# Hybrid attention, linear-recurrence and feed-forward layers over 512 tokens

A Trainium2 kernel in Tile, and a series of changes to it. Each change is traced through the code, then its result is given.

`block1` runs a sparse-attention branch and a recurrent branch and merges them into `xT`; `block2` then runs two layers, each with `mix` (differential, grouped-query, neighbourhood and latent attention, four heads each) and feed-forward passes. Weights and activations are split into a float32r high part and a remainder, so TensorE multiplies both and accumulates in PSUM banks, while ScalarE and VectorE evacuate the banks and, with GpSimd, normalise and form softmax. In `mix`, a loop over `i` emits `soft` of one head, `prep` of the next and `pv` of the previous one, and `fill.pump` steps the projections of later groups in between. Tiles come from pools whose tags rotate over `bufs` slots. The framework records every tile access, derives the semaphores from it, and releases a slot when all accesses of its tile are done.

## The inputs

The reference program's inputs, by name, type and shape:

~~~text
x: float32 [1, 512, 1024]
norm1_g: float32 [1, 1024]
w_in: float32 [1, 1024, 6704]
q_norm_g: float32 [1, 64]
k_norm_g: float32 [1, 3, 64]
cmp_pos_k: float32 [1, 32, 64]
cmp_w1_k: float32 [1, 32, 64, 256]
cmp_b1_k: float32 [1, 256]
cmp_w2_k: float32 [1, 256, 64]
cmp_b2_k: float32 [1, 64]
cmp_pos_v: float32 [1, 32, 64]
cmp_w1_v: float32 [1, 32, 64, 256]
cmp_b1_v: float32 [1, 256]
cmp_w2_v: float32 [1, 256, 64]
cmp_b2_v: float32 [1, 64]
conv_w: float32 [1, 4, 1, 1024]
conv_b: float32 [1, 1024]
lru_wa: float32 [1, 16, 64, 64]
lru_ba: float32 [1, 1024]
lru_wi: float32 [1, 16, 64, 64]
lru_bi: float32 [1, 1024]
lru_lambda: float32 [1, 1024]
w_o_attn: float32 [1, 1024, 1024]
w_o_lru: float32 [1, 1024, 1024]
w_out: float32 [1, 1024, 1024]
norm2_g: float32 [1, 1024]
w_gate: float32 [1, 1024, 2816]
w_up: float32 [1, 1024, 2816]
w_down: float32 [1, 2816, 1024]
ffn1_norm_2: float32 [2, 1024]
ffn1_w_gate_2: float32 [2, 1024, 2816]
ffn1_w_up_2: float32 [2, 1024, 2816]
ffn1_w_down_2: float32 [2, 2816, 1024]
mix_norm_2: float32 [2, 1024]
w_in_2: float32 [2, 1024, 2464]
na_q_norm_2: float32 [2, 64]
na_k_norm_2: float32 [2, 64]
na_rpb_2: float32 [2, 4, 15, 31]
na_beta_2: float32 [2, 256]
mla_q_lat_norm_2: float32 [2, 256]
mla_w_uq_2: float32 [2, 256, 384]
mla_kv_lat_norm_2: float32 [2, 128]
mla_w_ukv_2: float32 [2, 128, 512]
mla_q_norm_2: float32 [2, 96]
mla_k_norm_2: float32 [2, 96]
mla_beta_2: float32 [2, 256]
diff_q_norm_2: float32 [2, 32]
diff_k_norm_2: float32 [2, 32]
diff_lambda_2: float32 [2, 4, 32]
diff_subln_2: float32 [2, 64]
gqa_q_norm_2: float32 [2, 64]
gqa_k_norm_2: float32 [2, 64]
gqa_beta_2: float32 [2, 256]
w_out_2: float32 [2, 1024, 1024]
ffn2_norm_2: float32 [2, 1024]
ffn2_w_gate_2: float32 [2, 1024, 2816]
ffn2_w_up_2: float32 [2, 1024, 2816]
ffn2_w_down_2: float32 [2, 2816, 1024]
final_norm_2: float32 [2, 1024]
t5_bias_2: float32 [32, 4]
~~~

## The kernel

This version passes the check below. Parts that the changes do not touch are left out, as marked.

~~~python
import math
from contextlib import ExitStack
import concourse.bass as bass
import concourse.tile as tile
from concourse import mybir
FT = mybir.dt.float32
FR = mybir.dt.float32r
AF = mybir.ActivationFunctionType
OP = mybir.AluOpType
AX = mybir.AxisListType.X
PSUM = bass.MemoryType.PSUM
DRAM = bass.MemoryType.DRAM
EPS = 1e-6
BIG = 1e30
T = 512
COLS = {}
ROWS = {}
def _layout():
    n = 0
    for name, w in [("norm1", 8), ("norm2", 8), ("conv_w", 32), ("conv_b", 8), ("lru_ba", 8), ("lru_bi", 8),
                    ("lam", 8), ("ffn1", 16), ("mix", 16), ("ffn2", 16), ("final", 16), ("na_beta", 4),
                    ("mla_beta", 4), ("gqa_beta", 4), ("qlat", 4), ("kvlat", 2), ("subln", 2)]:
        COLS[name] = n
        n += w
    COLS["_n"] = n
    n = 0
    for name, w in [("gq", 64), ("gk", 192), ("b1k", 256), ("b1v", 256), ("b2k", 64), ("b2v", 64)]:
        ROWS[name] = n
        n += w
    ROWS["_1"] = n
    n = 0
    for name, w in [("naq", 64), ("nak", 64), ("mq", 96), ("mk", 96), ("dq", 32), ("dk", 32), ("gqq", 64),
                    ("gqk", 64), ("dl", 128)]:
        ROWS[name] = n
        n += w
    ROWS["_2"] = n
_layout()
RATE = [2] * 5 + [1.5] * 5 + [1] * 7
def pick(w, m):
    return w[0][:, m * 128:m * 128 + 128], w[1][:, m * 128:m * 128 + 128]
def whole(gen):
    while True:
        try:
            next(gen)
        except StopIteration as e:
            return e.value
class Fill:
    def __init__(self):
        self.todo = []
    def add(self, *gens):
        self.todo += gens
    def pump(self, n=1):
        while n and self.todo:
# ... lines 54 to 56 left out
            except StopIteration:
                self.todo.pop(0)
    def drain(self):
        while self.todo:
            self.pump()
class Kern:
# ... lines 63 to 68 left out
    def weights(self, bufs):
        self.wb = bufs
        return self.tc.tile_pool(name="w", bufs=1)
    def bank(self, tag="mm"):
        return self.ps.tile([128, 512], FT, tag=tag, name="ps_" + tag, bufs=1 if tag in "on" else 2)
# ... lines 74 to 76 left out
    def stream(self, src, K, C):
# ... lines 78 to 81 left out
        for h in range(0, K, st):
            n = min(st, K - h)
            raw = self.wp.tile([128, 1024], FT, tag="raw", name="raw", bufs=2)
            with tc.high_priority(offset=6000):
                nc.sync.dma_start(raw[:, :n * C], src[:, h * C:(h + n) * C])
            for i in range(0, n, sp):
                c = min(sp, n - i) * C
                hi = self.wp.tile([128, 512], FR, tag="hi", name="hi", bufs=self.wb)
                lo = self.wp.tile([128, 512], FR, tag="lo", name="lo", bufs=self.wb)
# ... lines 91 to 99 left out
        return get
    def feat(self, ps, w, ks, mh, ml, start=True, stop=True):
        mm = self.nc.tensor.matmul
        for j, (kw, km) in enumerate(ks):
# ... lines 104 to 108 left out
    def feat2(self, w, ks, mh, ml):
        return whole(self.feat2_(w, ks, mh, ml))
# ... lines 111 to 118 left out
    def tok(self, w, K, C, xh, xl):
        return whole(self.tok_(w, K, C, xh, xl))
# ... lines 121 to 136 left out
    def rstd(self, ss, width, n, tag, bufs=2):
        nc = self.nc
        m = self.sm.tile([128, n], FT, tag=tag + "m", name=tag + "m", bufs=bufs)
        nc.vector.tensor_scalar(m, ss, 1.0 / width, EPS, op0=OP.mult, op1=OP.add)
        r = self.sm.tile([128, n], FT, tag=tag, name=tag, bufs=bufs)
# ... lines 142 to 149 left out
    def bcast(self, r, pool=None, tag="rB", bufs=1):
# ... lines 151 to 155 left out
        rB = (pool or self.rbp).tile([128, T], FT, tag=tag, name=tag, bufs=bufs)
        nc.scalar.copy(rB, ps)
        return rB
    def split(self, hi, lo, src):
        self.nc.scalar.activation(hi, src, AF.Copy)
        self.nc.vector.tensor_sub(lo, src, hi.bitcast(FT))
    def norm_k(self, xk, k, g, xh, xl, acc):
        nc = self.nc
        sq = self.tp.tile([128, T], FT, tag="sq", name="sq", bufs=2)
# ... lines 165 to 174 left out
    def run(self):
        tc, nc, I = self.tc, self.nc, self.I
        with ExitStack() as st:
            self.st = st
            E = st.enter_context
            self.ps = E(tc.tile_pool(name="ps", bufs=1, space=PSUM))
            self.wide, self.turn = False, 0
            self.cp = E(tc.tile_pool(name="consts", bufs=1))
            self.tp = E(tc.tile_pool(name="tmp", bufs=1))
            self.sm = E(tc.tile_pool(name="small", bufs=1))
            self.rbp = E(tc.tile_pool(name="rb", bufs=1))
            self.xp = E(tc.tile_pool(name="xhl", bufs=1))
            cp = self.cp
            self.cols = cp.tile([128, COLS["_n"]], FT, name="cols")
            nc.sync.dma_start(self.cols, I["cols"])
            self.ident = cp.tile([128, 128], FT, name="ident")
            nc.sync.dma_start(self.ident, I["ident"])
            self.ones = cp.tile([128, 1], FT, name="ones")
            nc.vector.memset(self.ones, 1.0)
            self.mhalf = cp.tile([128, 32], FT, name="mhalf")
            nc.vector.memset(self.mhalf, -0.5)
            self.dp = E(tc.tile_pool(name="dram", bufs=1, space=DRAM))
            self.bo2 = cp.tile([128, 2], FT, name="bo2")
            nc.sync.dma_start(self.bo2, I["bo2"])
            self.block1()
            self.block2()
    def skews(self, pa):
        tc, nc, I = self.tc, self.nc, self.I
        self.t5d = self.dp.tile([4, 128, 1024], FT, name="t5d")
        tab = pa.tile([32, 4], FT, name="tab")
        nc.sync.dma_start(tab, I["t5"])
        one = pa.tile([32, 1024], FT, tag="tq", name="one")
        nc.sync.dma_start(one, I["t5_hot"])
        for h in range(4):
            o = pa.tile([128, 1024], FT, tag="Vt", name="t5o", bufs=2)
            for i in range(2):
                ps = self.bank()
                nc.tensor.matmul(ps, tab[:, h:h + 1].to_broadcast([32, 128]), one[:, i * T:i * T + T],
                                 start=True, stop=True)
                nc.scalar.activation(o[:, i * T:i * T + T], ps, AF.Copy, scale=-1.0)
            nc.sync.dma_start(self.t5d[h], o)
    def skews_na(self):
        self.rpd = self.dp.tile([2, 16, 4 * 960], FT, name="rpd")
        for l in range(2):
            src = self.I["rpb"][l].rearrange("h a b -> (h a b)")
            self.nc.sync.dma_start(self.rpd[l], src.partition_broadcast(16))
    def new_x(self):
        xh = self.xp.tile([128, 8, T], FR, tag="xh", name="xh")
        xl = self.xp.tile([128, 8, T], FR, tag="xl", name="xl")
        return xh, xl
    def block1(self):
        tc, nc, I = self.tc, self.nc, self.I
        V, S, G, PE = nc.vector, nc.scalar, nc.gpsimd, nc.tensor
        with tc.tile_pool(name="attnT", bufs=1, side="right") as par, tc.tile_pool(name="yT", bufs=1, side="right") as py, \
                ExitStack() as left:
            attnT = par.tile([128, 8, T], FT, name="attnT")
            yT = py.tile([128, 8, T], FT, name="yT")
            with self.weights(4) as self.wp:
                xh, xl = self.new_x()
                acc = self.new_acc()
                with tc.tile_pool(name="xin", bufs=1) as xp:
                    xk = [xp.tile([128, T], FT, tag="xk", name="xk", bufs=8) for _ in range(8)]
# ... lines 237 to 243 left out
                with tc.tile_pool(name="ph_a", bufs=1) as pa:
# ... lines 245 to 248 left out
            phl = left.enter_context(tc.tile_pool(name="ah", bufs=1))
            ah, al = phl.tile([128, 8, T], FR, name="ah"), phl.tile([128, 8, T], FR, name="al")
            lh, ll = phl.tile([128, 8, T], FR, name="lh"), phl.tile([128, 8, T], FR, name="ll")
# ... lines 252 to 256 left out
        with tc.tile_pool(name="ph_m", bufs=1, side="right") as pm:
            mh, ml = pm.tile([128, 8, T], FR, name="mh"), pm.tile([128, 8, T], FR, name="ml")
            with left_, tc.tile_pool(name="ph_t", bufs=1) as pt:
                self.merge(pt, ah, al, lh, ll, mh, ml)
            px = self.st.enter_context(tc.tile_pool(name="xT", bufs=1))
            self.xT = xT = px.tile([128, 8, T], FT, name="xT")
# ... lines 263 to 268 left out
    def new_acc(self):
        return self.tp.tile([128, T], FT, tag="acc", name="acc", bufs=1)
# ... lines 271 to 274 left out
        def tile_done(k):
            self.norm_k(xT[:, k], k, self.col(gname, g0 + k), xh, xl, acc)
# ... lines 277 to 290 left out
    def merge(self, pm, ah, al, lh, ll, mh, ml):
        nc, I = self.nc, self.I
        V, S, G = nc.vector, nc.scalar, nc.gpsimd
        xh, xl, rB = self.xh, self.xl, self.rB
        ks = [(k, k) for k in range(8)]
        for j in range(4):
            t = [pm.tile([128, 2, T], FT, tag=f"t{br}", name=f"t{br}", bufs=1) for br in range(2)]
# ... lines 298 to 313 left out
    def lru(self, pl, yT):
        tc, nc, I = self.tc, self.nc, self.I
        V, S, G = nc.vector, nc.scalar, nc.gpsimd
        xh, xl, rB = self.xh, self.xl, self.rB
        ks = [(k, k) for k in range(8)]
        c = pl.tile([128, 8, 8], FT, name="spc")
# ... lines 320 to 337 left out
        hb = pl.tile([128, 16], FT, name="hb")
        V.tensor_scalar(hb, self.col("lru_ba", 0, 16), 0.5, None, op0=OP.mult)
        def hot():
            return tc.high_priority(offset=2500)
        def proj(j, t):
            t["j"] = j
            for n, (src, tag) in enumerate((("w_lx", "xb"), ("w_lg", "gz"))):
                w = self.stream(I[src][j], 8, 256)
                if n == 0:
                    xb = t["xb"] = pl.tile([128, 2, 3 + T], FT, tag="xb", name="xb")
                    V.memset(xb[:, :, 0:3], 0.0)
                else:
                    gz = t["gz"] = pl.tile([128, 2, T], FT, tag="gz", name="gz")
                ps = yield from self.feat2_(w, ks, lambda k: xh[:, k], lambda k: xl[:, k])
                for m in range(2):
                    with hot():
                        V.tensor_mul(gz[:, m] if n else xb[:, m, 3:], ps[m], rB)
            raw = pl.tile([128, T], FT, tag="ti", name="bdr")
            nc.sync.dma_start(raw, I["w_bd"][:, j * T:j * T + T])
            t["bd"] = bh, bl = pl.tile([128, T], FR, tag="bdh", name="bdh"), pl.tile([128, T], FR, tag="bdl", name="bdl")
            self.split(bh, bl, raw)
            t["c"] = []
        def conv(t, m):
            f = 2 * t["j"] + m
            xb = t["xb"]
            xc = pl.tile([128, T], FT, tag="xc", name="xc")
            ch, cl = (pl.tile([128, T], FR, tag=n, name=n, bufs=1) for n in ("ch", "cl"))
# ... lines 365 to 370 left out
        def gates(t, m):
            f = 2 * t["j"] + m
            y = yT[:, f]
            if m == 0:
                t["a"] = [self.tp.tile([128, T], FT, tag="sq", name="a", bufs=2) for _ in range(2)]
                t["ti"] = pl.tile([128, 2, T], FT, tag="ti", name="ti")
# ... lines 377 to 400 left out
    def ffn(self, f, half, norm):
        tc, nc, I = self.tc, self.nc, self.I
        V, S, G = nc.vector, nc.scalar, nc.gpsimd
        xh, xl, rB, xT = self.xh, self.xl, self.rB, self.xT
        ks = [(k, k) for k in range(8)]
        with tc.tile_pool(name="ph_f", bufs=1) as pf:
            self.pf = pf
            fh = [pf.tile([128, n, T], FR, name=f"fh{i}") for i, n in enumerate((8, 8, 6))]
            fl = [pf.tile([128, n, T], FR, name=f"fl{i}") for i, n in enumerate((8, 8, 6))]
            for j in range(11):
                wg = self.stream(I["w_g"][f, j], 8, 256)
                wu = self.stream(I["w_u"][f, j], 8, 256)
                z = [pf.tile([128, T], FT, tag="z", name="z", bufs=3) for m in range(2)]
# ... lines 414 to 418 left out
                for m in range(2):
                    k = 2 * j + m
                    u = pf.tile([128, T], FT, tag="u", name="u", bufs=2)
# ... lines 422 to 436 left out
    def block2(self):
        nc, tc, I = self.nc, self.tc, self.I
        V, S, G = nc.vector, nc.scalar, nc.gpsimd
        xT = self.xT
        for l in range(2):
            self.dump(f"xf1_{l}", xT)
            norm = self.norm("ffn2", 8 * l)
            self.wide = False
            with tc.tile_pool(name="ph_x", bufs=1) as px:
                self.mix(px, l, norm)
            self.wide = True
            self.dump(f"xm_{l}", xT)
            self.ffn(2 + 2 * l, 0.5, self.final_norm(l))
            self.dump(f"xo_{l}", xT)
            if l == 0:
                self.ffn(3, 0.5, self.norm("mix", 8))
    def final_norm(self, l):
        nc = self.nc
        V, S, G = nc.vector, nc.scalar, nc.gpsimd
# ... lines 456 to 458 left out
        if not last:
            xh, xl = self.new_x()
            acc2 = []
            gg = self.sm.tile([128, 8], FT, tag="gg", name="gg")
            V.tensor_mul(gg, self.col("final", 8 * l, 8), self.col("ffn1", 8 * l + 8, 8))
        def tile_done(k):
            xk, gf = xT[:, k], self.col("final", 8 * l + k)
            sq = self.tp.tile([128, T], FT, tag="sq", name="sq", bufs=2)
# ... lines 467 to 471 left out
            sq = self.tp.tile([128, T], FT, tag="sq", name="sq", bufs=2)
            if k == 0:
                acc2.append(self.pf.tile([128, T], FT, name="acc2"))
# ... lines 475 to 480 left out
        def finish():
            rf = self.rstd(self.tokred(acc, self.ones, 1), 1024, 4, "rt")
            if not last:
                m = self.sm.tile([128, 4], FT, tag="rt2", name="rt2")
# ... lines 485 to 496 left out
    def mix(self, px, l, norm):
        tc, nc, I = self.tc, self.nc, self.I
        V, S, G, PE = nc.vector, nc.scalar, nc.gpsimd, nc.tensor
        r, xh, xl, ident, xT = self.r, self.xh, self.xl, self.ident, self.xT
        def tl(tag, shape, dt=FT, bufs=1, name=None):
            return px.tile(shape, dt, tag=tag, name=name or tag, bufs=bufs)
        def small(tag, shape, bufs=3):
            return self.sm.tile([128] + shape, FT, tag=tag, name=tag, bufs=bufs)
        def hot():
            return tc.high_priority(offset=2500)
# ... lines 507 to 509 left out
        nc.sync.dma_start(namask, I["namask"])
        def row(name, n):
            return rows[:, ROWS[name]:ROWS[name] + n]
        def proj(src, C, evac):
            w = self.stream(src, 8, C)
            ps = yield from self.tok_(w, 8, C, lambda k: xh[:, k], lambda k: xl[:, k])
            with hot():
                for tb in range(4):
                    evac(tb, ps[tb], r[:, tb:tb + 1])
        def to(dst):
            def evac(tb, ps, rt):
                S.activation(dst[:, tb], ps[:, :dst.shape[-1]], AF.Copy, scale=rt)
            return evac
        def vevac(Vt, ps, rt):
            S.activation(Vt[..., 0:64], ps, AF.Copy, scale=rt)
            V.scalar_tensor_tensor(Vt[..., 64:128], ps, rt, Vt[..., 0:64].bitcast(FT), op0=OP.mult, op1=OP.subtract)
        def v4(ps):
            return ps[:, :256].rearrange("p (h d) -> p h d", d=64)
        def sqp():
            return tl("sqp", [128, T], FT, 2)
        def sums(t, n, d):
            ss = small("hs", [4, n], 4)
            for tb in range(4):
                sv = sqp()[:, :n * d].rearrange("p (h d) -> p h d", d=d)
                G.tensor_tensor(sv, t[:, tb], t[:, tb], op=OP.mult)
                V.tensor_reduce(ss[:, tb], sv, axis=AX, op=OP.add)
            return ss
        def factors(ss, n, d, tag):
            return self.rstd(ss.rearrange("p t n -> p (t n)"), d, 4 * n, tag, 4).rearrange("p (t n) -> p t n", n=n)
        def rope_n(rope, t, tb, n, d):
            a = sqp()[:, :n * d].rearrange("p (h d) -> p h d", d=d)
            G.tensor_tensor(a, t, rope[:, 1, tb, None, :].to_broadcast([128, n, d]), op=OP.mult)
            G.tensor_tensor(t, t, rope[:, 0, tb, None, :].to_broadcast([128, n, d]), op=OP.mult)
            for i in range(0, d, 32):
                for u, v in ((i, i + 16), (i + 16, i)):
                    V.tensor_add(t[:, :, u:u + 16], t[:, :, u:u + 16], a[:, :, v:v + 16])
        def bcm(t, f, n, d):
            V.tensor_mul(t, t, f[:, :, None].to_broadcast([128, n, d]))
        def transp(src):
            ps = self.bank("t")
# ... lines 550 to 553 left out
        def qtile():
            return tl("qT", [128, T], FR, 4)
        def ktile():
            return tl("kT", [128, T], FR, 4)
        def same(a):
            return a
        def as_cb(a):
            return a.rearrange("p (b r c) -> p b r c", b=4, r=8)
        def tok_cb(a):
            return a.rearrange("p (r b c) -> p b r c", r=8, b=4)
        def pair_T(src, hh, of=same, to_=same):
            b = 64 * hh
            q = qtile()
# ... lines 567 to 573 left out
        def ptile():
            return tl("P", [128, T], FT, 8)
# ... lines 576 to 587 left out
        def values(vt):
            def pv(t, kb):
                if kb == 0:
                    t["O"] = self.bank("o")
                O, P = t["O"], t["P"]
# ... lines 593 to 595 left out
                ph, pl = tl("PTh", [128, T], FR, 3), tl("PTl", [128, T], FR, 3)
                self.split(ph, pl, ps)
                PE.matmul(O, vt(kb), ph, start=kb == 0, stop=False)
                PE.matmul(O, vt(kb), pl, start=False, stop=kb == 3)
            return pv
        def finish(y, hh, of=same, to_=same):
            def fin(t):
                O = t["O"]
                oc = tl("PTh", [128, T], FT, 3, name="oc")
                S.copy(oc[0:64], O[64:128])
                b = 64 * (hh % 2)
                V.tensor_add(to_(y()[b:b + 64]), of(O[0:64]), of(oc[0:64]))
            return fin
        def ypair(n=2):
            got = {}
            def y(i):
                if i not in got:
                    got[i] = tl("y", [128, T], FT, 2)
                return got[i]
            return y
        def ysplit(y, g, rb):
            V.scalar_tensor_tensor(y, y, g, rb, op0=OP.mult, op1=OP.mult)
            h, o = tl("yhl", [128, T], FR, 8), tl("yhl", [128, T], FR, 8)
            self.split(h, o, y)
            return h, o
        def ysum(y):
            acc, sq = (self.tp.tile([128, T], FT, tag="sq", name="sq", bufs=2) for _ in range(2))
            S.activation(acc, y(0), AF.Square)
            S.activation(sq, y(1), AF.Square)
            V.tensor_add(acc, acc, sq)
            return self.bcast(self.rstd(self.tokred(acc, self.ones, 1), 256, 4, "ry"))
# ... lines 627 to 649 left out
        def diff():
# ... lines 651 to 667 left out
            q8, k8 = (t.rearrange("p t (h d) -> p t h d", d=32) for t in (q, k))
            def projs():
                yield from proj(w_c[0], 256, to(q))
                rq = factors(sums(q8, 8, 32), 8, 32, "rq2")
                for tb in range(4):
                    bcm(q8[:, tb], rq[:, tb], 8, 32)
                yield from proj(w_c[1], 256, to(k))
                rk = factors(sums(k8, 8, 32), 8, 32, "rk2")
                for tb in range(4):
                    bcm(k8[:, tb], rk[:, tb], 8, 32)
                yield from proj(w_c[2], 256, lambda tb, ps, rt: vevac(Vt[:, tb], v4(ps), rt))
            ys = ypair()
            ones32 = self.ones[:, 0:1, None, None]
            def head(h):
                t = {}
                def prep(j):
                    if j == 0:
                        t["toep"] = tl("g4", [128, 896], FT, 2, name="toep")
                        s = self.t5d[h]
                        nc.sync.dma_start(t["toep"], bass.AP(tensor=s.tensor, offset=s.offset + 127,
                                                             ap=[[1023, 128], [1, 896]]))
                        t["qk"] = []
                    if j % 2 == 0:
                        return
                    i = 2 * h + j // 2
                    rep = tl("rep", [128, 4, 3, 32], FT, 2)
                    G.tensor_tensor(rep, q8[:, :, i, None, :].to_broadcast([128, 4, 3, 32]),
                                    ones32.to_broadcast([128, 4, 3, 32]), op=OP.mult)
                    ps = transp(lambda tb: rep[:, tb].rearrange("p a d -> p (a d)"))
                    qT = qtile()
                    S.activation(qT[:96], ps[:96], AF.Copy)
                    V.tensor_sub(qT[64:96], ps[64:96], qT[64:96].bitcast(FT))
                    rep2 = tl("rep", [128, 4, 3, 32], FT, 2)
                    G.tensor_tensor(rep2, k8[:, :, i, None, :].to_broadcast([128, 4, 3, 32]),
                                    gd[:, None, None, :].to_broadcast([128, 4, 3, 32]), op=OP.mult)
                    ps = transp(lambda tb: rep2[:, tb].rearrange("p a d -> p (a d)"))
                    kT = ktile()
                    S.activation(kT[:96], ps[:96], AF.Copy)
                    V.tensor_sub(kT[32:64], ps[32:64], kT[32:64].bitcast(FT))
                    t["qk"].append((qT, kT))
                def soft(qb):
                    if qb == 0:
                        t["P"] = []
                    st = small("std", [2, 3])
                    pp = []
                    for m in range(2):
                        qT, kT = t["qk"][m]
                        mn, sm, rc = (st[:, m, i:i + 1] for i in range(3))
                        ps = self.bank("s")
                        PE.matmul(ps, qT[:96, qb * 128:qb * 128 + 128], kT[:96], start=True, stop=True)
                        p = tl("P1", [128, T], FT, 2) if m else ptile()
                        V.tensor_tensor_reduce(p, ps, t["toep"][:, 384 - qb * 128:896 - qb * 128], 1.0, 3e38,
                                               op0=OP.add, op1=OP.min, accum_out=mn)
                        S.activation(p, p, AF.Exp, scale=-1.0, bias=mn, accum_out=sm)
                        pp.append(p)
                    V.reciprocal(st[:, :, 2:3], st[:, :, 1:2])
                    G.tensor_scalar(pp[1], pp[1], st[:, 1, 2:3], nlam, op0=OP.mult, op1=OP.mult)
                    V.scalar_tensor_tensor(pp[0], pp[0], st[:, 0, 2:3], pp[1], op0=OP.mult, op1=OP.add)
                    t["P"].append(pp[0])
                pv = values(lambda kb: Vt[:, kb, h])
                return dict(prep=prep, soft=soft, pv=lambda kb: pv(t, kb),
                            fin=lambda: finish(lambda: ys(h // 2), h)(t))
            def tail(pair):
                y = ys(pair)
                sq = self.tp.tile([128, T], FT, tag="sq", name="sq", bufs=2)
                S.activation(sq, y, AF.Square)
                ry = self.rstd(self.tokred(sq, self.bo2, 2), 64, 8, "ry8").rearrange("p (t h) -> p t h", h=2)
                rr = self.tp.tile([128, T], FT, tag="sq", name="rr", bufs=2)
# ... lines 736 to 740 left out
                rb = self.rbp.tile([128, T], FT, tag="rB", name="rY", bufs=1)
                S.copy(rb, ps)
                return ysplit(y, sub, rb)
            return projs(), [head(h) for h in range(4)], tail
        def gqa():
            rope = tl("rope", [128, 2, 4, 64])
            nc.sync.dma_start(rope, I["rope"][:, :, :, 0:64])
            w_d = I["w_d2"][l]
            q, k = tl("tq", [128, 4, 256], FT, 2), tl("tk", [128, 4, 128], FT, 2)
            Vt = tl("Vt2", [128, 4, 2, 128], FR)
            def evac(tb, ps, rt):
                S.activation(k[:, tb], ps[:, 0:128], AF.Copy, scale=rt)
                vevac(Vt[:, tb], ps[:, 128:256].rearrange("p (h d) -> p h d", d=64), rt)
            def post(t, n, g, sc):
                th = t.rearrange("p t (h d) -> p t h d", d=64)
                f = factors(sums(th, n, 64), n, 64, "rq2")
                gb = g[:, None, :].to_broadcast([128, n, 64])
                for tb in range(4):
                    bcm(th[:, tb], f[:, tb], n, 64)
                    V.scalar_tensor_tensor(th[:, tb], th[:, tb], sc, gb, op0=OP.mult, op1=OP.mult)
                    rope_n(rope, th[:, tb], tb, n, 64)
            def projs():
                yield from proj(w_d[1], 256, evac)
                post(k, 2, row("gqk", 64), 0.125)
                yield from proj(w_d[0], 256, to(q))
                post(q, 4, row("gqq", 64), 1.0)
            ys = ypair()
            sh = {}
            def head(h):
                t = {}
                kvh = h // 2
                def prep(j):
                    if h % 2 == 0 and j == 0:
                        kd = tl("rep", [128, 4, 2, 64], FT, 2)
                        G.tensor_tensor(kd, k[:, :, None, kvh * 64:kvh * 64 + 64].to_broadcast([128, 4, 2, 64]),
                                        self.ones[:, 0:1, None, None].to_broadcast([128, 4, 2, 64]), op=OP.mult)
                        sh[kvh] = kpair(transp(lambda tb: kd[:, tb].rearrange("p a d -> p (a d)")))
                    if h % 2 == 0 and j == 1:
                        qs = transp(lambda tb: q[:, tb, kvh * 128:kvh * 128 + 128])
                        sh[kvh, "q"] = [pair_T(qs, hh) for hh in range(2)]
                def soft(qb):
                    ps = self.bank("s")
                    qT = sh[kvh, "q"][h % 2][:, qb * 128:qb * 128 + 128]
                    kh, kl = sh[kvh]
                    PE.matmul(ps, qT, kh, start=True, stop=False)
                    PE.matmul(ps, qT, kl, start=False, stop=True)
                    plain(ps, t, qb)
                pv = values(lambda kb: Vt[:, kb, kvh])
                return dict(prep=prep, soft=soft, pv=lambda kb: pv(t, kb),
                            fin=lambda: finish(lambda: ys(kvh), h)(t))
            return projs(), [head(h) for h in range(4)], lambda: ynorm(ys, self.col("gqa_beta", 2 * l, 2))
        def na():
            w_a = I["w_a2"][l]
            q, k = tl("tq", [128, 4, 256], FT, 2), tl("tk", [128, 4, 256], FT, 2)
            vd = self.dp.tile([T, 512], FT, tag="vd", name="vd", bufs=2)
# ... lines 796 to 801 left out
            def post(t):
                th = t.rearrange("p t (h d) -> p t h d", d=64)
                f = factors(sums(th, 4, 64), 4, 64, "rq2")
                for tb in range(4):
                    bcm(th[:, tb], f[:, tb], 4, 64)
            def projs():
                for i, t in enumerate((q, k)):
                    yield from proj(w_a[i], 256, to(t))
                    post(t)
                yield from proj(w_a[2], 256, evac)
# ... lines 812 to 814 left out
            CB = ((0, 16), (8, 8), (24, 8), (32, 0))
            def head(h):
                t = {}
                def prep(j):
                    if j == 0:
# ... lines 820 to 824 left out
                        E = t["E"] = tl("E", [128, 8, 48])
# ... lines 826 to 838 left out
                def soft(cb):
# ... lines 840 to 844 left out
                    B = tl("P1", [128, 8, 32], FT, 2, name="nab")
# ... lines 846 to 859 left out
                    G.tensor_scalar(p, p, rc, 1.0, op0=OP.mult, op1=OP.mult)
                def pv(j):
                    if j == 0:
                        t["O"] = self.bank("o")
# ... lines 864 to 880 left out
        def mla():
            rope = tl("rope", [128, 2, 4, 32])
            nc.sync.dma_start(rope, I["rope"][:, :, :, 64:96])
            cq, ck = tl("tq", [128, 4, 256], FT, 2), tl("tk", [128, 4, 160], FT, 2)
            kr = ck[:, :, 128:160]
            gmk = tl("gmk", [128, 96])
            v = {}
            def latent(i, src, g):
# ... lines 889 to 891 left out
                h, o = v["lat"][i]
                S.activation(h, ps, AF.Copy, scale=g)
                V.scalar_tensor_tensor(o, ps, g, h.bitcast(FT), op0=OP.mult, op1=OP.subtract)
            def projs():
                yield from proj(I["w_b2k"][l], 160, to(ck))
                V.tensor_scalar(gmk, row("mk", 96), 96 ** -0.5, None, op0=OP.mult)
                rkl = factors(sums(ck[:, :, None, 0:128], 1, 128), 1, 128, "rlk")
                skr = sums(kr[:, :, None, :], 1, 32)
                yield from proj(I["w_b2q"][l], 256, to(cq))
                box = self.xp.tile([128, 8, T], FT, tag="xh", name="box").rearrange("p a b -> p (a b)")
                box2 = self.xp.tile([128, 8, T], FR, tag="xl", name="box2").rearrange("p a b -> p (a b)")
                qm = v["q"] = box[:, :1536].rearrange("p (t h d) -> p t h d", t=4, h=4)
                km = v["k"] = box[:, 1536:3072].rearrange("p (t h d) -> p t h d", t=4, h=4)
                Vt = v["v"] = box2[:, :2048].rearrange("p (t h d) -> p t h d", t=4, h=4)
                lat = v["lat"] = [[box2[:, 2048 + (2 * i + j) * T:2560 + (2 * i + j) * T] for j in range(2)]
                                  for i in range(2)]
                kvl = tl("Vt", [128, 2, T], FR, name="kvl")
                lat.append([kvl[:, j] for j in range(2)])
                latent(2, ck[:, :, 0:128], self.col("kvlat", l))
                rql = factors(sums(cq[:, :, None, :], 1, 256), 1, 256, "rlq")
# ... lines 912 to 914 left out
                for tb in range(4):
                    ps = self.bank()
                    sl = slice(tb * 128, tb * 128 + 128)
                    wh, wl = w(0)
                    PE.matmul(ps, lat[2][0][:, sl], wh, start=True, stop=False)
                    PE.matmul(ps, lat[2][0][:, sl], wl, start=False, stop=False)
                    PE.matmul(ps, lat[2][1][:, sl], wh, start=False, stop=True)
                    pv = ps.rearrange("p (h d) -> p h d", d=128)
                    with hot():
# ... lines 924 to 957 left out
            def head(h):
                t = {}
                def prep(j):
                    if j == 0:
                        t["k"] = kpair(transp(lambda tb: v["k"][:, tb, h]), 96)
                    if j == 2:
                        ps = transp(lambda tb: v["q"][:, tb, h])
                        qh, ql = t["q"] = qtile(), qtile()
                        self.split(qh[:96], ql[:96], ps[:96])
                def soft(qb):
                    (kh, kl), (qh, ql) = t["k"], t["q"]
                    sl = slice(qb * 128, qb * 128 + 128)
                    ps = self.bank("s")
                    PE.matmul(ps, qh[:96, sl], kh[:96], start=True, stop=False)
                    PE.matmul(ps, qh[:96, sl], kl[:96], start=False, stop=False)
                    PE.matmul(ps, ql[:96, sl], kh[:96], start=False, stop=True)
                    plain(ps, t, qb)
                pv = values(lambda kb: v["v"][:, kb, h])
                return dict(prep=prep, soft=soft, pv=lambda kb: pv(t, kb),
                            fin=lambda: finish(lambda: ys(h // 2), h)(t))
            beta = self.col("mla_beta", 2 * l, 2)
            def tail(pair):
                y, g = ys(pair), beta[:, pair:pair + 1]
                h, o = tl("yhl", [128, T], FR, 8), tl("yhl", [128, T], FR, 8)
                S.activation(h, y, AF.Copy, scale=g)
                V.scalar_tensor_tensor(o, y, g, h.bitcast(FT), op0=OP.mult, op1=OP.subtract)
                return h, o
            return projs(), [head(h) for h in range(4)], tail, lambda: ysum(ys)
        Yc, Yb = [], []
        fill = Fill()
        projs, tasks, tail_c = diff()
        whole(projs)
        projs, heads, tail_d = gqa()
        tasks += heads
        fill.add(projs)
        def emit(i, what, *j):
            if 0 <= i < len(tasks):
                tasks[i][what](*j)
        for j in range(4):
            emit(0, "prep", j)
        due = 0
        for i in range(-1, 16):
            if i == 2:
                fill.drain()
                projs, heads, tail_a = na()
                tasks += heads
                fill.add(projs)
            if i == 4:
                projs, heads, tail_b, sum_b = mla()
                tasks += heads
                fill.add(projs)
            if i == 9:
                fill.drain()
                fill.add(wout([(2, Yc), (3, Yd)]))
            if i == 13:
                fill.add(wout([(0, Ya)]))
            for j in range(4):
                emit(i + 1, "soft", j)
                due += RATE[i + 1]
                fill.pump(int(due))
                due -= int(due)
                emit(i + 2, "prep", j)
                emit(i, "pv", j)
            emit(i, "fin")
            if i in (1, 3):
                Yc.append(tail_c(i // 2))
            if i == 7:
                Yd = tail_d()
            if i == 11:
                Ya = tail_a()
            if i in (13, 15):
                Yb.append(tail_b((i - 12) // 2))
        fill.drain()
        rb = sum_b()
        whole(wout([(1, Yb)], rb, last=True))
        norm[1]()
    def nsa(self, pa, attnT, lru):
        tc, nc, I = self.tc, self.nc, self.I
        V, S, G, PE = nc.vector, nc.scalar, nc.gpsimd, nc.tensor
        r, rB, xh, xl, ident = self.r, self.rB, self.xh, self.xl, self.ident
        def tl(tag, shape, dt=FT, bufs=1, name=None):
            return pa.tile(shape, dt, tag=tag, name=name or tag, bufs=bufs)
        def hot():
            return tc.high_priority(offset=2500)
        def load(name, shape, src):
            t = pa.tile(shape, FT, name=name)
            nc.sync.dma_start(t, src)
            return t
        posd = load("posd", [128, 2, 32], I["posd"])
        n = ROWS["b1k"]
        rows = load("rows1", [128, n], I["rows1"][0:n].partition_broadcast(128))
        b1 = tl("alibi", [128, T], FT, 2, name="b1")
        nc.sync.dma_start(b1, I["rows1"][n:n + T].partition_broadcast(128))
        b2 = load("b2", [128, 2, 64], I["rows1"][n + T:n + T + 128].rearrange("(a b) -> a b", b=64).partition_broadcast(128))
        zsel = tl("alibi", [128, 4, 128], FT, 2, name="zsel")
        nc.sync.dma_start(zsel, I["zsel"])
        dist = load("dist", [128, T], I["dist"])
        slopes = load("slopes", [128, 16], I["slopes"])
        rv = load("rv", [128, 4], I["rv"])
        gk = pa.tile([128, 3, 64], FT, name="gk")
        gq = rows[:, ROWS["gq"]:ROWS["gq"] + 64]
        V.scalar_tensor_tensor(gk, rows[:, ROWS["gk"]:ROWS["gk"] + 192].rearrange("p (a d) -> p a d", d=64),
                               -0.125, gq[:, None, :].to_broadcast([128, 3, 64]), op0=OP.mult, op1=OP.mult)
        kch = pa.tile([128, 128], FR, name="kch")
        kcl = pa.tile([128, 128], FR, name="kcl")
        vcr = [pa.tile([128, 128], FR, name=f"vcr{g}") for g in range(4)]
        def cblock():
            return tl("ct", [128, T], FT, 4)
        def compress_in(kv):
# ... lines 1067 to 1069 left out
            for m in range(2):
                c = cblock()
                with hot():
                    V.tensor_mul(c, ps[m], rB)
                ct.append(c)
            return ct
        def compress(kv, ct):
            xb = [tl("Vt", [128, 8, 4, 32], FT, 2, name="xb") for _ in range(2)]
            xbh, xbl = [], []
            with hot():
                for j in range(2):
                    V.memset(xb[j][:, :, :, 31:32], 0.0)
# ... lines 1082 to 1117 left out
            with hot():
                ps = self.bank("t")
                for f in range(2):
                    wh, wl = w2(f)
                    sl = slice(f * 128, f * 128 + 128)
                    PE.matmul(ps[:, :64], hh[:, sl], wh, start=f == 0, stop=False)
                    PE.matmul(ps[:, :64], hh[:, sl], wl, start=False, stop=False)
                    PE.matmul(ps[:, :64], hl[:, sl], wh, start=False, stop=f == 1)
                o = cblock()
                V.tensor_add(o[:, :64], ps[:, :64], b2[:, kv])
                if kv == 0:
                    V.tensor_mul(o[:, 64:128], o[:, :64], o[:, :64])
                    ss = self.sm.tile([128, 1], FT, tag="ss1", name="ss1", bufs=2)
                    V.tensor_reduce(ss, o[:, 64:128], axis=AX, op=OP.add)
                    rc = self.rstd(ss, 64, 1, "rc")
                    for d in range(2):
                        V.scalar_tensor_tensor(o[:, 128 + 64 * d:192 + 64 * d], o[:, :64], rc, gk[:, 0, :],
                                               op0=OP.mult, op1=OP.mult)
                    tps = self.bank("t")
                    PE.transpose(tps[:, :128], o[:, 128:256], ident)
                    self.split(kch, kcl, tps[:, :128])
                else:
                    vh = pa.tile([128, 128], FR, name="vch")
                    self.split(vh[:, :64], vh[:, 64:], o[:, :64])
                    ps = self.bank("t")
                    for g in range(4):
                        PE.matmul(ps[:, g * 128:g * 128 + 128], zsel[:, g], vh.bitcast(FT), start=True, stop=True)
                    for g in range(4):
                        S.activation(vcr[g], ps[:, g * 128:g * 128 + 128], AF.Copy)
        def xk(x):
            return lambda k: x[:, k]
        gt = pa.tile([128, 4, 4, 4, 3], FT, name="gt")
        def gates():
            w = self.stream(I["w_gt"], 8, 48)
            ps = self.bank()
            self.feat(ps[0:48], w, [(k, k) for k in range(8)], xk(xh), xk(xl))
            with hot():
                gs = cblock()
                V.tensor_mul(gs[0:48], ps[0:48], rB[0:48])
# ... lines 1157 to 1184 left out
        def post_q(g, t):
            qv = t["q"].rearrange("p t (h d) -> p (t h) d", d=64)
            ss = self.sm.tile([128, 16], FT, tag="ss16", name="ss16", bufs=2)
# ... lines 1188 to 1194 left out
        def post_k(g, t):
# ... lines 1196 to 1199 left out
            ss = self.sm.tile([128, 8], FT, tag="ss8", name="ss8", bufs=2)
# ... lines 1201 to 1204 left out
        def q_pair(g, t, pair):
# ... lines 1206 to 1208 left out
            for hh in range(2):
                q = tl("qT", [128, T], FR, 6)
                b = hh * 64
                S.activation(q[0:64], tps[b:b + 64], AF.Copy)
                V.tensor_sub(q[64:128], tps[b:b + 64], q[0:64].bitcast(FT))
                t["qT"].append(q)
        def k_branch(g, t, br):
            kd = tl("tkd", [128, 4, 2, 64])
            V.tensor_mul(kd, t["k"][:, :, br, None, :].to_broadcast([128, 4, 2, 64]),
                         gk[:, 1 + br, None, None, :].to_broadcast([128, 4, 2, 64]))
            tps = self.bank("t")
            for tb in range(4):
                PE.transpose(tps[:, tb * 128:tb * 128 + 128], kd[:, tb].rearrange("p a d -> p (a d)"), ident)
            kh, kl = tl("kT", [128, T], FR, 6), tl("kT", [128, T], FR, 6)
            self.split(kh, kl, tps)
            t["kT"].append((kh, kl))
        def cmp_soft(g, t):
            qT = t["qT"]
            cb = cblock()
            nc.sync.dma_start(cb, I["cbias"][g])
            ps = self.bank("s")
            for qb in range(4):
                for hh in range(4):
                    o = (qb * 4 + hh) * 32
                    sl = slice(qb * 128, qb * 128 + 128)
                    PE.matmul(ps[:, o:o + 32], qT[hh][:, sl], kch[:, g * 32:g * 32 + 32], start=True, stop=False)
                    PE.matmul(ps[:, o:o + 32], qT[hh][:, sl], kcl[:, g * 32:g * 32 + 32], start=False, stop=True)
            pcf = t["pc"] = cblock()
            pc = pcf.rearrange("p (a n) -> p a n", n=32)
            V.tensor_add(pcf, ps, cb)
            mn = self.sm.tile([128, 16], FT, tag="mn16", name="mn16", bufs=2)
            V.tensor_reduce(mn, pc, axis=AX, op=OP.min)
            V.tensor_sub(pc, pc, mn[:, :, None].to_broadcast([128, 16, 32]))
            S.activation(pcf, pcf, AF.Exp, scale=-1.0)
            sc = self.sm.tile([128, 16], FT, tag="sc16", name="sc16", bufs=2)
            V.tensor_reduce(sc, pc, axis=AX, op=OP.add)
            V.reciprocal(sc, sc)
            s4 = sc.rearrange("p (a b) -> p a b", b=4)
            V.tensor_mul(s4, s4, t["g"][:, :, :, 0])
            V.tensor_mul(pc, pc, sc[:, :, None].to_broadcast([128, 16, 32]))
        def cmp_T(g, t):
            tps = self.bank("t")
            for qb in range(4):
                PE.transpose(tps[:, qb * 128:qb * 128 + 128], t["pc"][:, qb * 128:qb * 128 + 128], ident)
            t["pT"] = h, o = tl("ct", [128, T], FR, 4, name="pch"), tl("ct", [128, T], FR, 4, name="pcl")
            self.split(h, o, tps)
        def soft(u, qb):
            g, hh, br, t = u
# ... lines 1257 to 1260 left out
            if qb == 0:
                t["P", br] = tl("P", [128, 1280], FT, 2)
                t["st", br] = self.sm.tile([128, 3, 4], FT, tag="st4", name="st4", bufs=3)
            L = qb * 128 + 128
# ... lines 1265 to 1278 left out
        def pv(u, kb):
            g, hh, br, t = u
            if br == 0 and kb == 0:
                O = t["O"] = self.bank("on"[hh % 2])
# ... lines 1283 to 1286 left out
            N = T - kb * 128
# ... lines 1288 to 1294 left out
        def fin(u):
# ... lines 1296 to 1298 left out
            O = t["O"]
# ... lines 1300 to 1353 left out
def host(inputs):
# ... lines 1355 to 1357 left out
    A = {}
    def blocks(w, C):
        K, N = w.shape[0] // 128, w.shape[1]
        return np.ascontiguousarray(w.reshape(K, 128, N // C, C).transpose(2, 1, 0, 3)).reshape(N // C, 128, K * C)
    def c128(v):
        return np.asarray(v).reshape(-1, 128).T
# ... lines 1364 to 1452 left out
    for cb, c0 in enumerate((0, 8, 24, 32)):
# ... lines 1454 to 1456 left out
        nm[:, cb] = np.tile(np.where((kc >= st) & (kc < st + 16), 0, BIG), (8, 1))
# ... lines 1458 to 1475 left out
def kernel(**inputs):
    import numpy as np
    import concourse.bacc as bacc
    from concourse.bass_utils import run_bass_kernel_spmd as run
    arrays = host(inputs)
    nc = bacc.Bacc("TRN2", target_bir_lowering=False, num_devices=1)
    I = {n: nc.dram_tensor("in_" + n, a.shape, mybir.dt.from_np(a.dtype), kind="ExternalInput").ap()
         for n, a in arrays.items()}
    out = nc.dram_tensor("out0", (128, 8, T), FT, kind="ExternalOutput").ap()
    with tile.TileContext(nc, schedule_with_timeline_sim=True) as tc:
        Kern(tc, I, out).run()
    r = run(nc, [{"in_" + n: a for n, a in arrays.items()}], core_ids=[0])
    y = r.results[0]["out0"]
    return np.ascontiguousarray(y.transpose(1, 0, 2).reshape(1024, T).T)[None]
~~~

## The check

Each version is built for the chip and then run in the instruction-level simulator with its race detector on. The run must end, and the outputs must be finite and agree with the reference within bounds. A version can fail by a data race (a PSUM bank conflict among them), a semaphore race, a deadlock, NaN or inf, wrong values, a read of memory that it has not written, or a refusal by the build. The simulator fills memory that was never written with NaN and refuses most reads of bytes that still belong to an earlier tile. Tile gives a tile its slot at its first write; tiles of one tag take their slots in the order in which the code first writes them, while other ready work may be reordered; a deadlock over slots is found when the kernel is built.

## Change 1, to the kernel above

~~~diff
--- before.py
+++ after.py
@@ -1482,7 +1482,7 @@
     I = {n: nc.dram_tensor("in_" + n, a.shape, mybir.dt.from_np(a.dtype), kind="ExternalInput").ap()
          for n, a in arrays.items()}
     out = nc.dram_tensor("out0", (128, 8, T), FT, kind="ExternalOutput").ap()
-    with tile.TileContext(nc, schedule_with_timeline_sim=True) as tc:
+    with tile.TileContext(nc) as tc:
         Kern(tc, I, out).run()
     r = run(nc, [{"in_" + n: a for n, a in arrays.items()}], core_ids=[0])
     y = r.results[0]["out0"]
~~~

This drops `schedule_with_timeline_sim=True` from the `TileContext`, so the instructions are ordered by the default scheduler. Two things are to be checked: whether every rotating tag, such as `raw`, `hi`, `lo` and `P`, still gets a free slot under the new order, and whether the hand-built `bass.AP` read of `t5d` into `toep` stays ordered after the writes made in `skews`.

`raw` is declared with `bufs=2`, `hi` and `lo` with `bufs=self.wb`, and `P` in `mix` with 8. A first write waits until its tag has a free slot, and a release waits for all accesses of the tile. Under either scheduler a tag hands out slots in the code's order of first writes, so running ready work earlier never gives a slot to a tile out of turn. What can finally run is therefore fixed by the recorded accesses and the `bufs` counts, and the diff edits neither. The kernel above completes with that same set, so every slot comes free here too.

Each `nc.sync.dma_start(self.t5d[h], o)` writes 131,072 elements of `t5d`. The read carries `tensor=s.tensor`, starts at `s.offset + 127` and ends at 127 + 127·1023 + 895 = 130,943, inside the slab of `h`. It is recorded as a read behind that store and waits for its semaphore; a scheduler orders ready work and cannot cross a recorded dependency.

Verdict: it passes the check.

Result: the version passed the check.

## Change 2, to the kernel above

~~~diff
--- before.py
+++ after.py
@@ -199,20 +199,21 @@
             self.block1()
             self.block2()
     def skews(self, pa):
-        tc, nc, I = self.tc, self.nc, self.I
+        nc, I = self.nc, self.I
+        row = self.dp.tile([4, 1024], FT, name="t5r")
         self.t5d = self.dp.tile([4, 128, 1024], FT, name="t5d")
         tab = pa.tile([32, 4], FT, name="tab")
         nc.sync.dma_start(tab, I["t5"])
         one = pa.tile([32, 1024], FT, tag="tq", name="one")
         nc.sync.dma_start(one, I["t5_hot"])
+        o = pa.tile([4, 1024], FT, tag="Vt", name="t5o", bufs=2)
+        for i in range(2):
+            ps = self.bank()
+            nc.tensor.matmul(ps[0:4], tab, one[:, i * T:i * T + T], start=True, stop=True)
+            nc.scalar.activation(o[:, i * T:i * T + T], ps[0:4], AF.Copy, scale=-1.0)
+        nc.sync.dma_start(row, o)
         for h in range(4):
-            o = pa.tile([128, 1024], FT, tag="Vt", name="t5o", bufs=2)
-            for i in range(2):
-                ps = self.bank()
-                nc.tensor.matmul(ps, tab[:, h:h + 1].to_broadcast([32, 128]), one[:, i * T:i * T + T],
-                                 start=True, stop=True)
-                nc.scalar.activation(o[:, i * T:i * T + T], ps, AF.Copy, scale=-1.0)
-            nc.sync.dma_start(self.t5d[h], o)
+            nc.sync.dma_start(self.t5d[h], row[h].partition_broadcast(128))
     def skews_na(self):
         self.rpd = self.dp.tile([2, 16, 4 * 960], FT, name="rpd")
         for l in range(2):
@@ -531,7 +532,7 @@
             ss = small("hs", [4, n], 4)
             for tb in range(4):
                 sv = sqp()[:, :n * d].rearrange("p (h d) -> p h d", d=d)
-                G.tensor_tensor(sv, t[:, tb], t[:, tb], op=OP.mult)
+                S.activation(sv, t[:, tb], AF.Square)
                 V.tensor_reduce(ss[:, tb], sv, axis=AX, op=OP.add)
             return ss
         def factors(ss, n, d, tag):
@@ -1058,8 +1059,7 @@
         gq = rows[:, ROWS["gq"]:ROWS["gq"] + 64]
         V.scalar_tensor_tensor(gk, rows[:, ROWS["gk"]:ROWS["gk"] + 192].rearrange("p (a d) -> p a d", d=64),
                                -0.125, gq[:, None, :].to_broadcast([128, 3, 64]), op0=OP.mult, op1=OP.mult)
-        kch = pa.tile([128, 128], FR, name="kch")
-        kcl = pa.tile([128, 128], FR, name="kcl")
+        kc = pa.tile([128, 4, 64], FR, name="kc")
         vcr = [pa.tile([128, 128], FR, name=f"vcr{g}") for g in range(4)]
         def cblock():
             return tl("ct", [128, T], FT, 4)
@@ -1135,7 +1135,8 @@
                                                op0=OP.mult, op1=OP.mult)
                     tps = self.bank("t")
                     PE.transpose(tps[:, :128], o[:, 128:256], ident)
-                    self.split(kch, kcl, tps[:, :128])
+                    tv = tps[:, :128].rearrange("p (g n) -> p g n", n=32)
+                    self.split(kc[:, :, 0:32], kc[:, :, 32:64], tv)
                 else:
                     vh = pa.tile([128, 128], FR, name="vch")
                     self.split(vh[:, :64], vh[:, 64:], o[:, :64])
@@ -1226,16 +1227,19 @@
             qT = t["qT"]
             cb = cblock()
             nc.sync.dma_start(cb, I["cbias"][g])
-            ps = self.bank("s")
-            for qb in range(4):
-                for hh in range(4):
-                    o = (qb * 4 + hh) * 32
-                    sl = slice(qb * 128, qb * 128 + 128)
-                    PE.matmul(ps[:, o:o + 32], qT[hh][:, sl], kch[:, g * 32:g * 32 + 32], start=True, stop=False)
-                    PE.matmul(ps[:, o:o + 32], qT[hh][:, sl], kcl[:, g * 32:g * 32 + 32], start=False, stop=True)
             pcf = t["pc"] = cblock()
             pc = pcf.rearrange("p (a n) -> p a n", n=32)
-            V.tensor_add(pcf, ps, cb)
+            for i in range(2):
+                ps = self.bank("s")
+                for a in range(8):
+                    qb, hh = 2 * i + a // 4, a % 4
+                    PE.matmul(ps[:, a * 64:a * 64 + 64], qT[hh][:, qb * 128:qb * 128 + 128], kc[:, g], start=True,
+                              stop=True)
+                pv = ps.rearrange("p (a e n) -> p a e n", e=2, n=32)
+                cv = cb.rearrange("p (a n) -> p a n", n=32)
+                sl = slice(8 * i, 8 * i + 8)
+                V.tensor_add(pc[:, sl], pv[:, :, 0], cv[:, sl])
+                V.tensor_add(pc[:, sl], pv[:, :, 1], pc[:, sl])
             mn = self.sm.tile([128, 16], FT, tag="mn16", name="mn16", bufs=2)
             V.tensor_reduce(mn, pc, axis=AX, op=OP.min)
             V.tensor_sub(pc, pc, mn[:, :, None].to_broadcast([128, 16, 32]))
~~~

This builds the `t5d` rows once and broadcasts them through a DRAM tile `row`, moves the squares in `sums` to ScalarE, and packs `kch` and `kcl` into `kc` with two score banks. Two things are to be checked: whether each broadcast read of `row` follows its write, and whether the `pv` and `kc` views pair high and low halves with the right columns of `pc`.

One store, `nc.sync.dma_start(row, o)`, writes all 4 × 1024 elements of `row`, after two activations fill columns 0–511 and 512–1023 of `o`. Four DMAs then read `row[h]`. The Trainium skill's page "DMA: Bandwidth & Descriptors" says that a shared queue does not order such a pair; but `row` is a pool tile, so each read is recorded behind the store and waits for its completion semaphore. Each of the 128 rows of `t5d[h]` receives `row[h]`.

`split` puts group `g`'s high part at `kc[:, g, 0:32]` and its remainder at 32:64. Matmul `a` writes 64 columns at `a * 64`, and eight fill the 512-column bank, so in `pv` index `e` selects high or low scores. With `qb = 2 * i + a // 4` and `hh = a % 4`, block `8 * i + a` equals `qb * 4 + hh`, the block of `pc` and `cb` that `sl` names. Each add reads one PSUM operand, and each matmul starts and stops on its own columns. In `sums`, `V.tensor_reduce` waits for the square through `sv`.

Verdict: it passes the check.

Result: the version passed the check.

## Change 3, on top of change 2

~~~diff
--- before.py
+++ after.py
@@ -986,10 +986,10 @@
             return projs(), [head(h) for h in range(4)], tail, lambda: ysum(ys)
         Yc, Yb = [], []
         fill = Fill()
-        projs, tasks, tail_c = diff()
+        projs, hc, tail_c = diff()
         whole(projs)
-        projs, heads, tail_d = gqa()
-        tasks += heads
+        projs, hd, tail_d = gqa()
+        tasks = [x for p in zip(hc, hd) for x in p]
         fill.add(projs)
         def emit(i, what, *j):
             if 0 <= i < len(tasks):
@@ -998,8 +998,9 @@
             emit(0, "prep", j)
         due = 0
         for i in range(-1, 16):
+            if i == 0:
+                fill.drain()
             if i == 2:
-                fill.drain()
                 projs, heads, tail_a = na()
                 tasks += heads
                 fill.add(projs)
@@ -1020,8 +1021,8 @@
                 emit(i + 2, "prep", j)
                 emit(i, "pv", j)
             emit(i, "fin")
-            if i in (1, 3):
-                Yc.append(tail_c(i // 2))
+            if i in (2, 6):
+                Yc.append(tail_c(i // 4))
             if i == 7:
                 Yd = tail_d()
             if i == 11:
~~~

This interleaves the `diff` and `gqa` heads in `tasks`, drains `fill` at `i == 0` instead of `i == 2`, and calls `tail_c` at `i` 2 and 6. Two things are to be checked: whether `gqa`'s `k` and `q` are written before its first head's `prep` reads them, and whether two slots of tag `y` suffice for the tiles live between `fin` and the tails.

`tasks` now alternates diff and gqa heads: c0, d0, c1, d1, c2, d2, c3, d3. At `i == -1`, `emit(i + 2, "prep", j)` reaches `tasks[1]`, whose `prep` reads `k` at `j == 0` and `q` at `j == 1`. Two and four pumped steps precede these reads; `fill.drain()` stands later, at `i == 0`, and does not order them behind the writes. Such a fault would belong to the run, while slots are settled earlier, at the build.

Tag `y` has two slots. `fin` first writes diff pair 0 at `i` 0, gqa pair 0 at 1, diff pair 1 at 4 and gqa pair 1 at 5. `tail_c(0)` at 2 frees one, so at 5 both are held. Gqa pair 0 waits for `tail_d()` at 7, which is handed all of `ys`. Diff pair 1 waits for c3's `fin` and `tail_c(1)` at 6. That `fin` needs c3's `self.bank("o")`, a single slot, held by d2's `O`. The last reader of d2's `O` is `V.tensor_add(to_(y()[b:b + 64]), of(O[0:64]), of(oc[0:64]))`, itself waiting for the `y` slot. The circle is closed.

Verdict: it deadlocks.

Result: the version deadlocked.

~~~text
DeadlockException: Deadlock detected!
Tile sub_21334 (needed by I-21335, InstTensorScalarPtr from kernel.py::665) is waiting for a slot of tag 'sub' (without tag= or offset=, a tile's tag is its name) of pool 'small' (bufs=1); all of that tag's slots are held by sub_12104.
Tile y_14234 (needed by I-14235, InstTensorTensor from kernel.py::608) is waiting for a slot of tag 'y' (without tag= or offset=, a tile's tag is its name) of pool 'ph_x' (bufs=2); all of that tag's slots are held by y_13231, y_14019.
Tile ps_o_14286 (needed by I-14296, InstMatmult from kernel.py::599) is waiting for a slot of tag 'o' of pool 'ps' (bufs=1); all of that tag's slots are held by ps_o_14047.
[cut]
~~~

## Change 4, on top of change 1

~~~diff
--- before.py
+++ after.py
@@ -898,10 +898,10 @@
                 rkl = factors(sums(ck[:, :, None, 0:128], 1, 128), 1, 128, "rlk")
                 skr = sums(kr[:, :, None, :], 1, 32)
                 yield from proj(I["w_b2q"][l], 256, to(cq))
-                box = self.xp.tile([128, 8, T], FT, tag="xh", name="box").rearrange("p a b -> p (a b)")
+                box = self.xp.tile([128, 8, T], FR, tag="xh", name="box").rearrange("p a b -> p (a b)")
                 box2 = self.xp.tile([128, 8, T], FR, tag="xl", name="box2").rearrange("p a b -> p (a b)")
-                qm = v["q"] = box[:, :1536].rearrange("p (t h d) -> p t h d", t=4, h=4)
-                km = v["k"] = box[:, 1536:3072].rearrange("p (t h d) -> p t h d", t=4, h=4)
+                qm = v["q"] = box[:, :1536].bitcast(FT).rearrange("p (t h d) -> p t h d", t=4, h=4)
+                km = v["k"] = box[:, 1536:3072].bitcast(FT).rearrange("p (t h d) -> p t h d", t=4, h=4)
                 Vt = v["v"] = box2[:, :2048].rearrange("p (t h d) -> p t h d", t=4, h=4)
                 lat = v["lat"] = [[box2[:, 2048 + (2 * i + j) * T:2560 + (2 * i + j) * T] for j in range(2)]
                                   for i in range(2)]
~~~

This allocates `box` in `mla` as float32r instead of float32 and bitcasts the `qm` and `km` slices back to float32. Two things are to be checked: whether the bitcast views keep the shape, offset and dtype that every writer and reader of `v["q"]` and `v["k"]` needs, and whether `box` takes the `xh` slot only after the last read of the old `xh`.

`box` has 4,096 four-byte elements per partition. The slices `[:, :1536]` and `[:, 1536:3072]` hold 4·4·96 = 1,536 elements each; `.bitcast(FT)` keeps the width, so count and offset stay, and the rearrange yields [128, 4, 4, 96] in float32, the operand that the float32 declaration gave. A line that goes through `v["q"]` or `v["k"]` meets the same address, shape and dtype. `prep` hands these views to `transp`, and rounding to float32r follows from PSUM, in `self.split(qh[:96], ql[:96], ps[:96])` for the queries.

`new_x` makes `xh` in pool `xhl` with `bufs=1`, and both dtypes take 16 KiB per partition. The first write to `box` therefore waits for every recorded access of the old `xh`. In the printed lines of `mix` the reads come through `proj`: diff's generator runs whole before the loop, gqa's has ended by the `fill.drain()` at `i == 2`, na's stands ahead of mla's in `todo`, and mla's `w_b2k` and `w_b2q` projections precede the allocation in the code. These projections need nothing from `box`, so the slot comes free and is taken after the last read.

Verdict: it passes the check.

Result: the version passed the check.

## Change 5, on top of change 2

~~~diff
--- before.py
+++ after.py
@@ -35,7 +35,7 @@
         n += w
     ROWS["_2"] = n
 _layout()
-RATE = [2] * 5 + [1.5] * 5 + [1] * 7
+RATE = [4] + [2] * 4 + [1.5] * 5 + [1] * 7
 def pick(w, m):
     return w[0][:, m * 128:m * 128 + 128], w[1][:, m * 128:m * 128 + 128]
 def whole(gen):
@@ -998,8 +998,9 @@
             emit(0, "prep", j)
         due = 0
         for i in range(-1, 16):
+            if i == 0:
+                fill.drain()
             if i == 2:
-                fill.drain()
                 projs, heads, tail_a = na()
                 tasks += heads
                 fill.add(projs)
@@ -1020,8 +1021,8 @@
                 emit(i + 2, "prep", j)
                 emit(i, "pv", j)
             emit(i, "fin")
-            if i in (1, 3):
-                Yc.append(tail_c(i // 2))
+            if i in (2, 6):
+                Yc.append(tail_c(i // 4))
             if i == 7:
                 Yd = tail_d()
             if i == 11:
~~~

This raises the first `RATE` entry to 4, drains `fill` at `i == 0` instead of `i == 2`, and calls `tail_c` at `i` 2 and 6. Two things are to be checked: whether `gqa`'s second `y` tile can get one of two slots when `fin` writes it ahead of `tail_c(1)`, and whether `gqa`'s projections can finish by `i == 0` with the slots then free.

`fin` first writes the four `y` tiles at `i` 0, 2, 4 and 6: diff pairs 0 and 1, then gqa pairs 0 and 1. `tail_c(0)` at 2 frees the first slot, and gqa pair 0 takes it. At 6 the slots belong to diff pair 1 and gqa pair 0, so the add into gqa pair 1 waits. Diff pair 1 was completed by `fin` at 2 and 3; what remains is `tail_c(1)`, called right behind the waiting `fin`. That `fin` holds bank `o` and one `PTh` slot, while the printed lines of the tail take `sq`, `ry8`, `rB` and `yhl`, the last with 4 of 8 slots used. Ready work may be reordered, so the tail runs, frees a slot, and the add follows.

Sixteen steps are pumped at `i == -1`, and `fill.drain()` then steps gqa's generator to its end. It reads `xh`, `xl` and weights, and each `sqp` square is consumed by the next line's `tensor_reduce`. Gqa's heads read `q` and `k` from `tasks[4]` on, whose `prep` is emitted at `i == 2`; na's tiles are not created before that step.

Verdict: it passes the check.

Result: the version passed the check.
